# A change to a kernel

A Trainium2 kernel in Tile. Each change is traced through the code before it is run; then its result is given, and at the end why.

## The inputs

From the reference program:

~~~python
D_MODEL = 1024
BATCH = 1
SEQ = 512
DEPTH = 1
DEC_BATCH = 1
DEC_SEQ = 1024
PAST_LEN = 128
MLA_HEADS = 8
QK_NOPE = 128
QK_ROPE = 64
QK_HEAD = QK_NOPE + QK_ROPE
V_HEAD = 128
Q_LORA = 384
KV_LORA = 256
MLA_WIDTH = MLA_HEADS * V_HEAD
ROPE_THETA = 10000.0
Q_BLOCK = 128
SSM_EXPAND = 2
SSM_INNER = SSM_EXPAND * D_MODEL
SSM_HEADDIM = 64
SSM_HEADS = SSM_INNER // SSM_HEADDIM
SSM_GROUPS = 4
SSM_STATE = 128
SSM_CONV_DIM = SSM_INNER + 2 * SSM_GROUPS * SSM_STATE
CONV_WIDTH = 5
CHUNK = 128
EPS = 1e-6
IN_SIZES = (Q_LORA, KV_LORA, QK_ROPE, MLA_WIDTH,
            SSM_INNER, SSM_CONV_DIM, SSM_HEADS, SSM_HEADS,
            D_MODEL, D_MODEL)
N_IN = Q_LORA + KV_LORA + QK_ROPE + MLA_WIDTH + SSM_INNER + SSM_CONV_DIM + 2 * SSM_HEADS + 2 * D_MODEL
kernel_name = 'hybrid_mla_ssd_gated_encoder'
~~~

The reference program's inputs, by name, type and shape:

~~~text
x_prompt: float32 [1, 512, 1024]
x_sample: float32 [1, 1024, 1024]
c_prompt: float32 [1, 1024]
c_sample: float32 [1, 1024]
norm_g: float32 [1, 1024]
w_ada: float32 [1, 1024, 3072]
b_ada: float32 [1, 3072]
w_in: float32 [1, 1024, 8960]
q_a_norm: float32 [1, 384]
w_q_up: float32 [1, 384, 1536]
kv_a_norm: float32 [1, 256]
w_kv_up: float32 [1, 256, 2048]
q_norm: float32 [1, 192]
k_norm: float32 [1, 192]
w_proj_a: float32 [1, 1024, 1024]
conv_w: float32 [1, 5, 3072]
conv_b: float32 [1, 3072]
dt_bias_f: float32 [1, 32]
dt_bias_b: float32 [1, 32]
a_log_f: float32 [1, 32]
a_log_b: float32 [1, 32]
d_f: float32 [1, 32]
d_b: float32 [1, 32]
ssm_norm: float32 [1, 2048]
w_proj_b: float32 [1, 2048, 1024]
w_out: float32 [1, 1024, 1024]
~~~

## The kernel

This version passes the check below. Parts that the changes do not touch are left out, as marked.

~~~python
import numpy as np
import concourse.bass as bass
import concourse.tile as tile
from concourse import bacc as _bacc, mybir
from concourse.bass_utils import run_bass_kernel_spmd
F32 = mybir.dt.float32
F32R = mybir.dt.float32r
U8 = mybir.dt.uint8
AF = mybir.ActivationFunctionType
ALU = mybir.AluOpType
AX = mybir.AxisListType
PSUM = bass.MemoryType.PSUM
DRAM = bass.MemoryType.DRAM
P = 128
T = 1536
W = 512
NW = 3
DM = 1024
KD = 8
H = 8
NOPE = 128
ROPE = 64
QH = 192
G = 4
E = 8
# ... lines 26 to 34 stand in the diff
TH0, LT0, AL0 = 4, 3, 2
KSB, GTB = 2, 1
NCH = 12
EPS = 1e-6
SEQS = ((0, 512), (512, 1024))
COLS = {}
_off = 0
for _n, _c in (("norm_g", 8), ("b_ada", 24), ("q_a", 3), ("kv_a", 2), ("conv_b", 24), ("conv_w", 120),
               ("ssm_norm", 16), ("d_f", 16), ("d_b", 16), ("qn", 1), ("kn", 1)):
    COLS[_n] = (_off, _c)
    _off += _c
NCOLS = _off
BLK_KRDT = 5
BLK_GATE = 6
BLK_Z = 14
# ... lines 50 to 55 left out
def _body(nc, tc, A, O):
    V, S, GP, PE = nc.vector, nc.scalar, nc.gpsimd, nc.tensor
    pools = []
    def pool(name, bufs=1, space=None, side="left"):
        cm = tc.tile_pool(name=name, bufs=bufs, side=side) if space is None else tc.tile_pool(name=name, bufs=bufs, space=space)
# ... lines 61 to 63 left out
    def close(*names):
        for name in names:
            i = max(i for i, (n, _) in enumerate(pools) if n == name)
            pools.pop(i)[1].__exit__(None, None, None)
    def r32(ap):
        return ap.bitcast(F32)
    def sub(out, a, b):
        V.tensor_tensor(out, a, b, op=ALU.subtract)
    def mm3(out, ah, al, bh, bl, first, last):
        PE.matmul(out, lhsT=ah, rhs=bh, start=first, stop=False)
        PE.matmul(out, lhsT=ah, rhs=bl, start=False, stop=False)
        PE.matmul(out, lhsT=al, rhs=bh, start=False, stop=last)
    def rstd(out, ss, n):
        S.activation(out, ss, AF.Ln, bias=epsc, scale=1.0 / n)
        S.activation(out, out, AF.Exp, scale=-0.5)
    const = pool("const")
    dram = pool("dram", space=DRAM)
    cols = const.tile([P, NCOLS], F32, name="cols")
    nc.sync.dma_start(out=cols, in_=A["cols"])
    rows = const.tile([P, 256], F32, name="rows")
    nc.sync.dma_start(out=rows, in_=A["rows"].partition_broadcast(P))
    cmat = const.tile([P, 5, P], F32, name="cmat")
    nc.sync.dma_start(out=cmat, in_=A["cmat"])
    maskb = const.tile([P, P], U8, name="maskb")
    ident, triF, triB, selL, selF = (cmat[:, i, :] for i in range(5))
    V.tensor_scalar(maskb, triF, -1.0, 1.0, op0=ALU.mult, op1=ALU.add)
    ones = const.tile([P, P], F32, name="ones")
# ... lines 91 to 97 stand in the diff
        return cols[:, o:o + n]
    cT = const.tile([P, KD, 2], F32, name="cT")
    nc.sync.dma_start(out=cT, in_=A["cT"])
    sc = const.tile([P, KD, 2], F32, name="sc")
    V.tensor_scalar(cT, cT, 0.5, None, op0=ALU.mult)
    S.activation(sc, cT, AF.Tanh)
    V.scalar_tensor_tensor(sc, sc, 1.0, cT, op0=ALU.add, op1=ALU.mult)
    cwh = const.tile([P, 144], F32, name="cwh")
    V.tensor_scalar(cwh, cols[:, COLS["conv_b"][0]:COLS["conv_b"][0] + 144], 0.5, None, op0=ALU.mult)
    dsum = const.tile([P, 16], F32, name="dsum")
    V.tensor_tensor(dsum, col("d_f", 0, 16), col("d_b", 0, 16), op=ALU.add)
    gqk = const.tile([P, 1], F32, name="gqk")
    V.tensor_tensor(gqk, col("qn"), col("kn"), op=ALU.mult)
    mod = const.tile([P, 2, KD, 2], F32, name="mod")
    gate = const.tile([P, KD, 2], F32, name="gate")
    qcT = [[dram.tile([P, W], F32, name=f"qcT{i}_{w}") for w in range(NW)] for i in range(5)]
    qnT = [[dram.tile([P, W], F32, name=f"qnT{i}_{w}") for w in range(NW)] for i in range(5)]
    krD = dram.tile([P, NCH, ROPE], F32, name="krD")
    sgA = [[dram.tile([P, W], F32, name=f"sgA{i}_{w}") for w in range(NW)] for i in range(8)]
    tga = [[dram.tile([P, W], F32, name=f"tga{i}_{w}") for w in range(NW)] for i in range(8)]
    tgb = [[dram.tile([P, W], F32, name=f"tgb{i}_{w}") for w in range(NW)] for i in range(8)]
    aT = [[dram.tile([P, W], F32, name=f"aT{i}_{w}") for w in range(NW)] for i in range(8)]
# ... lines 120 to 125 stand in the diff
    V.tensor_copy(scH, sc)
    sub(scL, sc, r32(scH))
    hp = pool("hT")
    hH = [hp.tile([P, KD, W], F32R, name=f"hH{w}") for w in range(NW)]
    hL = [hp.tile([P, KD, W], F32R, name=f"hL{w}") for w in range(NW)]
# ... lines 131 to 155 stand in the diff
        xt = p0.tile([P, KD, W], F32, name="xt", bufs=3)
        for q in range(2):
            nc.sync.dma_start(out=xt[:, 4 * q:4 * q + 4, :], in_=A["xT"][w, :, 4 * q:4 * q + 4, :])
        xts.append(xt)
# ... lines 160 to 166 stand in the diff
            else:
                sq = p0.tile([P, W], F32, name="sq", bufs=3)
                S.activation(sq, xt[:, k, :], AF.Square)
                eng.tensor_tensor(ss, ss, sq, op=ALU.add)
        ps = smp.tile([P, W], F32, name="sm")
        PE.matmul(ps, lhsT=ones, rhs=ss, start=True, stop=True)
# ... lines 173 to 198 stand in the diff
    pS = pool("pb", side="right")
    def wsplit(src):
        ws = wp.tile([P, 4, P], F32, name="ws", bufs=WSB)
        nc.sync.dma_start(out=ws, in_=src)
        a = wp.tile([P, 4, P], F32R, name="wh", bufs=3)
        b = wp.tile([P, 4, P], F32R, name="wl", bufs=3)
        S.copy(a, ws)
        sub(b, ws, r32(a))
        return a, b
    def wblock(blk):
        return zip(*(wsplit(A["w_in"][blk, hf]) for hf in range(2)))
    def gate_ada(q):
        ps = smp.tile([2, W], F32, name="sm")
        for k in range(KD):
            wa = p1.tile([P, W], F32, name="raw0", bufs=1)
            nc.sync.dma_start(out=wa, in_=A["w_ada"][k, :, 16 * P + q * W:16 * P + (q + 1) * W])
            hl = p1.tile([P, 2 * W], F32, name="raw1", bufs=1).bitcast(F32R)
            ah, al = hl[:, :W], hl[:, W:]
            S.copy(ah, wa)
            sub(al, wa, r32(ah))
            mm3(ps, scH[:, k, :], scL[:, k, :], ah, al, k == 0, k == KD - 1)
            yield
        row = tmp("ft")
        S.copy(row[:2], ps)
        pt = smp.tile([P, 4, 2], F32, name="sm")
        for m in range(4):
            PE.transpose(out=pt[:, m, :], in_=row[:2, m * P:(m + 1) * P], identity=ident[:2, :2])
        gt = gate[:, 4 * q:4 * q + 4, :]
        V.tensor_tensor(gt, pt, col("b_ada", 16 + 4 * q, 4).unsqueeze(2).broadcast_to([P, 4, 2]), op=ALU.add)
        V.tensor_scalar(gt, gt, 0.5, None, op0=ALU.mult)
    def inproj_steps(blk, evac):
        wh, wl = wblock(blk)
        for w in range(NW):
            ps = mmp.tile([P, W], F32, name="mm")
            for k in range(KD):
                mm3(ps, wh[k // 4][:, k % 4, :], wl[k // 4][:, k % 4, :], hH[w][:, k, :], hL[w][:, k, :], k == 0, k == KD - 1)
            evac(w, ps)
            yield
    def inproj(blk, evac):
# ... lines 238 to 244 stand in the diff
        ws_ = slice(w * W, (w + 1) * W)
        ss = None
        for t in tiles:
            q = tmp("zt")
            S.activation(q, t[:, ws_], AF.Square)
            if ss is None:
                ss = q
            else:
                V.tensor_tensor(ss, ss, q, op=ALU.add)
        ps = smp.tile([P, W], F32, name="sm")
        PE.matmul(ps, lhsT=ones, rhs=ss, start=True, stop=True)
        rs = tmp("zt")
        rstd(rs, ps, n)
        for t, g, d in zip(tiles, gains, dst):
            V.scalar_tensor_tensor(t[:, ws_], t[:, ws_], g, rs, op0=ALU.mult, op1=ALU.mult)
            nc.sync.dma_start(out=d[w], in_=t[:, ws_])
    def norm_qc(w):
        r0 = p1.tile([P, W], F32, name="raw0", bufs=1)
        r1 = p1.tile([P, 2 * W], F32, name="raw1", bufs=1)
        ss, ts = r1[:, :W], (r0, r1[:, W:])
        n = 0
        for js, name in (((3, 4), "kv_a"), ((0, 1, 2), "q_a")):
            for i, j in enumerate(js):
                t, n = ts[n % 2], n + 1
                nc.sync.dma_start(out=t, in_=qcT[j][w])
                if i == 0:
                    S.activation(ss, t, AF.Square)
                else:
                    S.activation(t, t, AF.Square)
                    V.tensor_tensor(ss, ss, t, op=ALU.add)
            ps = smp.tile([P, W], F32, name="sm")
            PE.matmul(ps, lhsT=ones, rhs=ss, start=True, stop=True)
            rstd(ss, ps, len(js) * P)
            for i, j in enumerate(js):
                t, n = ts[n % 2], n + 1
                nc.sync.dma_start(out=t, in_=qcT[j][w])
                V.scalar_tensor_tensor(t, t, col(name, i), ss, op0=ALU.mult, op1=ALU.mult)
                nc.sync.dma_start(out=qnT[j][w], in_=t)
    def evsplit(hi, lo, src):
        S.copy(hi, src)
        sub(lo, src, r32(hi))
    def early():
# ... lines 287 to 289 left out
        krr = p2c.tile([P, NCH, ROPE], F32, name="krr")
        skr = p2c.tile([P, NCH], F32, name="skr")
        ca, cb = chtile(), chtile()
        rope = ca[:, 0:512].rearrange("p (b t r) -> p b t r", b=8, t=2)
        nc.sync.dma_start(out=rope, in_=A["rope"])
        ktab = ca[:, 512:1536].rearrange("p (b t r) -> p b t r", b=8, t=4)
        for tab, ro in ((ktab, 192), (qtab, 128)):
            for j, (tr, g0) in enumerate(((0, 0), (0, 32), (1, 32), (1, 0))):
                V.scalar_tensor_tensor(tab[:, :, j, :], rope[:, :, tr, :], -1.0 if j == 2 else 1.0,
                                       rows[:, ro + g0:ro + g0 + 32].unsqueeze(1).broadcast_to([P, 8, 32]), op0=ALU.mult, op1=ALU.mult)
        kr = cb[:, 0:768].rearrange("p (b r) -> p b r", b=NCH)
        nc.sync.dma_start(out=kr, in_=krD)
        krt = cb[:, 768:1536].rearrange("p (b r) -> p b r", b=NCH)
        kra = p1.tile([P, 2 * W], F32, name="raw1", bufs=1)[:, 0:768].rearrange("p (b r) -> p b r", b=NCH)
        S.activation(krt, kr, AF.Square)
        V.tensor_reduce(skr, krt, axis=AX.X, op=ALU.add)
        for (o, n) in SEQS:
            b0, nb = o // P, n // P
            bb = slice(b0, b0 + nb)
# ... lines 309 to 311 left out
        V.tensor_tensor(krr, kra, krt, op=ALU.add)
# ... lines 313 to 315 left out
    def loadsplit(pl, srcs, w):
        n = 6 if pl is p3 else 1
        hi = pl.tile([P, 4, W], F32R, name="hi", bufs=n)
        lo = pl.tile([P, 4, W], F32R, name="lo", bufs=n)
        for j in range(4):
            sg = pl.tile([P, W], F32, name="sg", bufs=4 if pl is p3 else 2)
# ... lines 322 to 324 left out
    def wq(src):
        ws = p3w.tile([P, 4, P], F32, name="ws", bufs=2)
        nc.sync.dma_start(out=ws, in_=src)
        a = p3w.tile([P, 4, P], F32R, name="wh", bufs=3)
        b = p3w.tile([P, 4, P], F32R, name="wl", bufs=3)
        evsplit(a, b, ws)
# ... lines 331 to 335 left out
    def kv_weights(pl, hd):
        wkh = pl.tile([P, 2, 256], F32R, name="wkh", bufs=1 if pl is p2c else 2)
        wkl = pl.tile([P, 2, 256], F32R, name="wkl", bufs=1 if pl is p2c else 2)
        for k in range(2):
            evsplit(wkh[:, k, :], wkl[:, k, :], stage(A["w_kv"][hd, k], 256))
# ... lines 341 to 351 left out
    inproj(BLK_KRDT, lambda w, ps: S.copy(kd[:, w * W:(w + 1) * W], ps))
    NDT = 2 * G * NCH * E
    ND = G * NCH * E
    c5 = lambda t: t.rearrange("p (d g c e) -> p d g c e", d=2, g=G, c=NCH)
# ... lines 356 to 358 left out
    kr = s2[:, :NDT].rearrange("p (c r) -> p c r", c=NCH)
    dtr = c5(s0[:, :NDT])
    dta = [c5(d0[i // 2][:, (i % 2) * NDT:(i % 2 + 1) * NDT]) for i in range(4)]
    for q in range(3):
        ps = smp.tile([P, 4, P], F32, name="sm")
        for i in range(4):
            c = q * 4 + i
            PE.transpose(out=ps[:, i, :], in_=kd[:, c * P:(c + 1) * P], identity=ident)
        S.copy(kr[:, q * 4:(q + 1) * 4, :], ps[:, :, 0:ROPE])
        for d in range(2):
            V.tensor_tensor(dtr[:, d, :, q * 4:(q + 1) * 4, :],
                            ps[:, :, 64 + 32 * d:96 + 32 * d].rearrange("p c (g e) -> p g c e", g=G),
                            rows[:, 32 * d:32 * d + 32].rearrange("p (g e) -> p g e", g=G).unsqueeze(2).broadcast_to([P, G, 4, E]),
                            op=ALU.add)
    nc.sync.dma_start(out=krD, in_=kr)
    x = fl(dtr)
    u = s0[:, NDT:]
    V.scalar_tensor_tensor(u, x, -1.0, x, op0=ALU.mult, op1=ALU.max)
    S.activation(u, u, AF.Exp, scale=-1.0)
    zz = s1[:, :NDT]
    V.tensor_scalar(zz, u, 2.0, None, op0=ALU.add)
    V.reciprocal(zz, zz)
    V.tensor_tensor(zz, zz, u, op=ALU.mult)
    z2 = u
    V.tensor_tensor(z2, zz, zz, op=ALU.mult)
    pq = s1[:, NDT:]
    V.tensor_scalar(pq, z2, 1.0 / 15.0, None, op0=ALU.mult)
    for cc in (13.0, 11.0, 9.0, 7.0, 5.0, 3.0):
        V.scalar_tensor_tensor(pq, pq, 1.0 / cc, z2, op0=ALU.add, op1=ALU.mult)
    V.scalar_tensor_tensor(pq, pq, 1.0, zz, op0=ALU.add, op1=ALU.mult)
# ... lines 389 to 395 stand in the diff
        for g in range(G):
            V.scalar_tensor_tensor(a[:, d, g], dta[0][:, d, g], -1.0,
                                   ea[:, 32 * d + 8 * g:32 * d + 8 * g + 8].unsqueeze(1).broadcast_to([P, NCH, E]),
                                   op0=ALU.mult, op1=ALU.mult)
    for d, (tri, sel) in enumerate(((triF, selL), (triB, selF))):
        ps = smp.tile([P, ND], F32, name="sm")
        PE.matmul(ps, lhsT=tri, rhs=a[:, d].rearrange("p g c e -> p (g c e)"), start=True, stop=True)
        ac = dta[1][:, d].rearrange("p g c e -> p (g c e)")
        S.copy(ac, ps)
        pl = smp.tile([P, ND], F32, name="sm")
        PE.matmul(pl, lhsT=sel, rhs=ac, start=True, stop=True)
        dc = dta[2][:, d].rearrange("p g c e -> p (g c e)")
        V.tensor_tensor(dc, pl, ac, op=ALU.subtract)
        V.tensor_scalar(dc, dc, 0.0, None, op0=ALU.min)
        S.activation(dc, dc, AF.Exp)
        V.tensor_tensor(dc, dc, dta[0][:, d].rearrange("p g c e -> p (g c e)"), op=ALU.mult)
        S.activation(dta[3][:, d].rearrange("p g c e -> p (g c e)"), pl, AF.Exp)
    for i in range(4):
        nc.sync.dma_start(out=dtD[:, i], in_=dta[i].rearrange("p d g c e -> p d g (c e)"))
    act = s1[:, :NDT].rearrange("p (c r) -> p c r", c=NCH)
    for d in range(2):
        for g in range(G):
            V.tensor_copy(act[:, :, 32 * d + 8 * g:32 * d + 8 * g + 8], dta[1][:, d, g])
# ... lines 419 to 425 stand in the diff
        if kind == "qc":
            def ev(w, ps):
                t = tmp("ft")
                S.copy(t, ps)
                nc.sync.dma_start(out=qcT[i][w], in_=t)
            return inproj_steps(i, ev)
        elif kind == "gate":
            def ev(w, ps):
                t = tmp("ft")
                S.activation(t, ps, AF.Tanh, scale=0.5)
                V.scalar_tensor_tensor(t, t, 1.0, ps, op0=ALU.add, op1=ALU.mult)
                nc.sync.dma_start(out=sgA[i][w], in_=t)
            return inproj_steps(BLK_GATE + i, ev)
        else:
            dst = tga if kind == "ga" else tgb
            def ev(w, ps):
                t = tmp("ft")
                S.activation(t, ps, AF.Tanh, scale=0.5)
# ... lines 444 to 447 left out
    normat = {NORM0 + NORMD * w: w for w in range(NW)}
    def conv_block(blk, out):
        tix = blk - BLK_XS
        raw1 = None
        def ev(w, ps):
            nonlocal raw1
            if w == 0:
                raw = p1.tile([P, W], F32, name="raw0", bufs=1)
                S.copy(raw, ps)
                conv(raw, 0, 512)
            else:
                if w == 1:
                    raw1 = p1.tile([P, 2 * W], F32, name="raw1", bufs=1)
                S.copy(raw1[:, (w - 1) * W:w * W], ps)
                if w == 2:
                    conv(raw1, 512, 1024)
        def conv(raw, o, n):
            acc = out[:, o:o + n]
            S.activation(acc, raw, AF.Identity, bias=cwh[:, tix:tix + 1], scale=cwh[:, 24 + 48 + tix:24 + 48 + tix + 1])
            for k in (1, 3, 0, 4):
                d = k - 2
                lo, hi = max(0, -d), min(n, n - d)
                V.scalar_tensor_tensor(acc[:, lo:hi], raw[:, lo + d:hi + d], cwh[:, 24 + 24 * k + tix:24 + 24 * k + tix + 1],
                                       acc[:, lo:hi], op0=ALU.mult, op1=ALU.add)
            S.activation(raw, acc, AF.Tanh)
            V.scalar_tensor_tensor(acc, raw, 1.0, acc, op0=ALU.add, op1=ALU.mult)
        inproj(blk, ev)
    pending = []
    for g in range(G):
        Bt, Ct = chtile(), chtile()
        xs = [chtile() for _ in range(4)]
        conv_block(BLK_B + g, Bt)
        if PEND == 1:
            for f in pending:
                f()
            pending = []
        conv_block(BLK_C + g, Ct)
        for i in range(4):
            conv_block(BLK_XS + 4 * g + i, xs[i])
# ... lines 487 to 544 stand in the diff
                e0 = u * HH
                ab = pS.tile([P, 2, HH, P], F32, name="ab", bufs=3)
                for d in range(2):
                    r0 = 32 * d + 8 * g + e0
                    nc.sync.dma_start(out=ab[:, d], in_=arD[c][r0:r0 + HH, :].partition_broadcast(P))
                cs = pS.tile([P, 2, HH, P], F32, name="cs", bufs=LAG + 2)
                S.activation(cs, ab, AF.Exp)
# ... lines 552 to 558 stand in the diff
                GP.tensor_tensor(wt, wt, t1, op=ALU.add)
                V.copy_predicated(ab[:, 0], maskb.unsqueeze(1).broadcast_to([P, HH, P]), ab[:, 1])
                S.activation(ab[:, 0], ab[:, 0], AF.Exp)
                V.tensor_tensor(wt, ab[:, 0], wt, op=ALU.mult)
                V.tensor_tensor(cs.rearrange("p d h l -> p (d h) l"), cs.rearrange("p d h l -> p (d h) l"),
                                Ct[:, cs_].unsqueeze(1).broadcast_to([P, 2 * HH, P]), op=ALU.mult)
                stt[c, u] = (wt, cs)
            def products(c, u):
                e0 = u * HH
                wt, cs = stt.pop((c, u))
                if u == 0:
                    stt[c]["py"] = yp.tile([P, 4, P], F32, name="py")
                py = stt[c]["py"]
                steps = [0] + ([1] if c > c0 else []) + ([2] if c < c1 - 1 else [])
                for pr in range(HH // 2):
                    for step in steps:
# ... lines 575 to 590 stand in the diff
            nu = E // HH
            us = [(c, u) for c in range(c0, c1) for u in range(nu)]
            for i in range(len(us) + LAG):
                if i < len(us):
                    c, u = us[i]
                    if u == 0:
                        head(c)
                    chain(c, u)
                if i >= LAG:
                    c, u = us[i - LAG]
                    products(c, u)
                    if u == nu - 1:
                        tail(c)
                yield
        def filling():
            for i in range(cuts[g], cuts[g + 1]):
                yield from filler(*fillers[i])
                if i in normat:
                    norm_qc(normat[i])
        fill = filling()
        due = 0.0
        def feed(n):
            nonlocal due
            due += n
            while due >= 1:
                due -= 1
                next(fill, None)
        for _ in prepass(*SEQS[0]):
            feed(RP)
        pre = prepass(*SEQS[1])
# ... lines 621 to 631 stand in the diff
            close("pb")
            early()
        ada_steps = gate_ada(g) if g < 2 else iter(())
        for i in range(4):
            def zev(w, ps, i=i):
                ws_ = slice(w * W, (w + 1) * W)
                t = tmp("zt")
                S.activation(t, ps, AF.Tanh, scale=0.5)
                V.scalar_tensor_tensor(t, t, 1.0, ps, op0=ALU.add, op1=ALU.mult)
                V.scalar_tensor_tensor(xs[i][:, ws_], t, 0.5, xs[i][:, ws_], op0=ALU.mult, op1=ALU.mult)
            for _ in inproj_steps(BLK_Z + 4 * g + i, zev):
                next(ada_steps, None)
        for w in range(NW):
            pending.append(lambda xs=xs, g=g, w=w: rms_cols(xs, [col("ssm_norm", 4 * g + i) for i in range(4)], 512, w, yT[4 * g:4 * g + 4]))
        if PEND == 0 or g == G - 1:
# ... lines 647 to 649 left out
    for f in fillers[cuts[G]:]:
        for _ in filler(*f):
            pass
    close("p1", "yp", "smp", "mmp", "wp", "hT")
# ... lines 654 to 657 left out
    def merge(*lists):
# ... lines 659 to 661 left out
        for _, _, _, f in sorted(out, key=lambda x: x[:3]):
            f()
    QR, KV, PT = {}, {}, {}
    def q_raw(si, pr, w):
        st = {}
        def start():
            if w == 0:
                wqh = p2.tile([P, 3, 384], F32R, name="wqh", bufs=1)
                wql = p2.tile([P, 3, 384], F32R, name="wql", bufs=1)
                for k in range(3):
                    evsplit(wqh[:, k, :], wql[:, k, :], stage(A["w_q"][pr, k], 384))
# ... lines 673 to 678 left out
        def block(b):
            qh, ql = QC[si, w]
            wqh, wql = QR[si, pr, "w"]
            bs = slice(b * P, (b + 1) * P)
            ps = spp.tile([P, W], F32, name="sp")
            for k in range(3):
                mm3(ps[:, :384], qh[:, k, bs], ql[:, k, bs], wqh[:, k, :], wql[:, k, :], k == 0, k == 2)
            S.copy(st["qrw"][:, b], ps[:, 0:256].rearrange("p (h d) -> p h d", h=2))
            sq = p2.tile([P, 2, QH], F32, name="sq", bufs=2)
            S.activation(sq[:, :, :P], ps[:, 0:256].rearrange("p (h d) -> p h d", h=2), AF.Square)
            S.activation(sq[:, :, P:], ps[:, 256:384].rearrange("p (h d) -> p h d", h=2), AF.Square)
            V.tensor_reduce(st["ssq"][:, b, :], sq, axis=AX.X, op=ALU.add)
# ... lines 691 to 693 left out
            V.tensor_tensor(qy[:, b], qv, qtab[:, tb, 0:2, :].rearrange("p t r -> p (t r)").unsqueeze(1).broadcast_to([P, 2, ROPE]), op=ALU.mult)
            V.tensor_tensor(qx[:, b, :, 0:32], qv[:, :, 32:64], qtab[:, tb, 2, :].unsqueeze(1).broadcast_to([P, 2, 32]), op=ALU.mult)
            V.tensor_tensor(qx[:, b, :, 32:64], qv[:, :, 0:32], qtab[:, tb, 3, :].unsqueeze(1).broadcast_to([P, 2, 32]), op=ALU.mult)
        def finish():
            for d in range(2):
                GP.tensor_tensor(st["qrr"].rearrange("p b h d -> p (b h) d")[:, :, 64 * d:64 * d + 64],
                                 st["qy"].rearrange("p b h r -> p (b h) r"), st["qx"].rearrange("p b h r -> p (b h) r"), op=ALU.add)
            rq = p2.tile([P, 4, 2], F32, name="rq", bufs=4)
            rqn = p2.tile([P, 4, 2], F32, name="rqn", bufs=4)
            V.tensor_scalar(st["ssq"], st["ssq"], QH * EPS, None, op0=ALU.add)
            GP.tensor_tensor(rq, st["ssq"], half[:, 0:8].rearrange("p (b h) -> p b h", h=2), op=ALU.pow)
# ... lines 705 to 707 left out
    def kv_prep(si, hd):
# ... lines 709 to 714 left out
        for w in range(n // W):
            st = {}
            def half_window(w, b2, st):
# ... lines 718 to 725 left out
                for b in range(2):
                    bs = slice((b2 * 2 + b) * P, (b2 * 2 + b + 1) * P)
                    for k in range(2):
                        mm3(ps[:, b], qh[:, 3 + k, bs], ql[:, 3 + k, bs], wkh[:, k, :], wkl[:, k, :], k == 0, k == 1)
                bb = slice(b2 * 2, b2 * 2 + 2)
                S.copy(st["krw"][:, bb], ps[:, :, 0:P])
                sq = p2.tile([P, 2, QH], F32, name="sq", bufs=2)
                S.activation(sq[:, :, :P], ps[:, :, 0:P], AF.Square)
                V.tensor_reduce(st["ssk"][:, bb], sq[:, :, :P], axis=AX.X, op=ALU.add)
                S.copy(st["vh"][:, bb], ps[:, :, P:])
                sub(st["vl"][:, bb], ps[:, :, P:], r32(st["vh"][:, bb]))
            def scale(w, st):
                rk = p2.tile([P, 4], F32, name="rk", bufs=2)
                bw = slice(o // P + w * 4, o // P + w * 4 + 4)
                V.tensor_tensor(st["ssk"], st["ssk"], skr[:, bw], op=ALU.add)
                V.tensor_scalar(st["ssk"], st["ssk"], 1.0 / QH, EPS, op0=ALU.mult, op1=ALU.add)
                GP.tensor_tensor(rk, st["ssk"], half[:, 0:4], op=ALU.pow)
                rkb = rk.unsqueeze(2).broadcast_to([P, 4, P])
                GP.tensor_tensor(st["krw"], st["krw"], rkb, op=ALU.mult)
                st["ks"] = p2.tile([P, 4, P], F32, name="ks", bufs=KSB)
                for d in range(2):
                    GP.tensor_tensor(st["ks"][:, :, 64 * d:64 * d + 64], krr[:, bw], rk.unsqueeze(2).broadcast_to([P, 4, ROPE]), op=ALU.mult)
            def turn_n(w, st):
# ... lines 749 to 751 left out
                for b in range(4):
                    PE.transpose(out=pn[:, b * P:(b + 1) * P], in_=st["krw"][:, b], identity=ident)
                evsplit(kh, kl, pn)
                st["k"] = (kh, kl)
            def turn_r(w, st):
                kx = p2.tile([P, W], F32R, name="kx", bufs=4)
                pk = spp.tile([P, W], F32, name="sp")
                for b in range(4):
                    PE.transpose(out=pk[:, b * P:(b + 1) * P], in_=st["ks"][:, b], identity=ident)
                S.copy(kx, pk)
                sub(kx[64:128], pk[64:128], r32(kx[64:128]))
                KV[si, hd, w] = (*st["k"], kx, st["vh"], st["vl"])
            th += [lambda w=w, st=st: half_window(w, 0, st), lambda w=w, st=st: half_window(w, 1, st), lambda w=w, st=st: scale(w, st)]
            late += [lambda w=w, st=st: turn_n(w, st), lambda w=w, st=st: turn_r(w, st)]
        return th, late
    def scores(u):
# ... lines 768 to 771 left out
        st = {}
        def turn_n():
# ... lines 774 to 777 left out
            for b in range(4):
                PE.transpose(out=pn[:, b * P:(b + 1) * P], in_=qrw[:, b, h], identity=ident)
            S.activation(nh, pn, AF.Copy, scale=gqk)
            V.scalar_tensor_tensor(nl, pn, gqk, r32(nh), op0=ALU.mult, op1=ALU.subtract)
            st["n"] = (nh, nl)
        def turn_r():
# ... lines 784 to 787 left out
            for b in range(4):
                PE.transpose(out=pk[:, b * P:(b + 1) * P], in_=qrr[:, b, h], identity=ident)
            S.copy(xh, pk)
            sub(xl, pk[0:64], r32(xh[0:64]))
            st["x"] = (xh, xl)
            PT[u] = []
        def block(b):
            (nh, nl), (xh, xl) = st["n"], st["x"]
            rq, rqn = QR[si, hd // 2, w][2:]
            bs = slice(b * P, (b + 1) * P)
            sm = p2.tile([P, 8], F32, name="smx", bufs=8)
            sps = []
            for k in range(nw):
                out = spp.tile([P, W], F32, name="sp")
                kh, kl, kx = KV[si, hd, k][:3]
                PE.matmul(out, lhsT=nh[:, bs], rhs=kh, start=True, stop=False)
                PE.matmul(out, lhsT=nh[:, bs], rhs=kl, start=False, stop=False)
                PE.matmul(out, lhsT=nl[:, bs], rhs=kh, start=False, stop=False)
                PE.matmul(out, lhsT=xh[:, bs], rhs=kx, start=False, stop=False)
                PE.matmul(out, lhsT=xl[:, bs], rhs=kx[0:64], start=False, stop=True)
                V.reduce_max(sm[:, k:k + 1], out, axis=AX.X)
                sps.append(out)
            if nw == 2:
                V.scalar_tensor_tensor(sm[:, 2:3], sm[:, 0:1], sm[:, 1:2], rqn[:, b, h:h + 1], op0=ALU.max, op1=ALU.mult)
            else:
                V.tensor_tensor(sm[:, 2:3], sm[:, 0:1], rqn[:, b, h:h + 1], op=ALU.mult)
            pp = [p2.tile([P, W], F32, name="pp", bufs=PPB) for _ in range(nw)]
            for k in range(nw):
                S.activation(pp[k], sps[k], AF.Exp, bias=sm[:, 2:3], scale=rq[:, b, h:h + 1], accum_out=sm[:, 3 + k:4 + k])
            if nw == 2:
                V.tensor_tensor(sm[:, 3:4], sm[:, 3:4], sm[:, 4:5], op=ALU.add)
            V.reciprocal(sm[:, 5:6], sm[:, 3:4])
            for k in range(nw):
                V.tensor_scalar(pp[k], pp[k], sm[:, 5:6], None, op0=ALU.mult)
            PT[u].append(pp)
        return [turn_n, turn_r], [lambda b=b: block(b) for b in range(4)]
    def values(u):
# ... lines 825 to 827 left out
        st = {}
        def block(sbk):
# ... lines 830 to 834 left out
            for b in range(4):
                PE.transpose(out=tp[:, b * P:(b + 1) * P], in_=PT[u][b][sbk // 4][:, sbk % 4 * P:(sbk % 4 + 1) * P], identity=ident)
# ... lines 837 to 840 left out
            mm3(st["po"], vh[:, sbk % 4, :], vl[:, sbk % 4, :], ph, pl, sbk == 0, sbk == nb - 1)
# ... lines 842 to 847 left out
    first = -TH0
    extra = {i: [[], []] for i in range(first, len(units))}
    def prep(i, *fs):
        extra[max(i, first)][0] += fs
    pth, plate = zip(*(kv_prep(0, hd) for hd in range(H)))
    for hd in range(1, H):
        th, late = pth[hd], plate[hd]
        i = max(first, hd - TH0)
# ... lines 856 to 859 left out
        extra[max(first, hd - LT0)][1 if LT0 < TH0 else 0] += late
# ... lines 861 to 882 left out
    for i in range(first, len(units)):
# ... lines 884 to 894 left out
        if i == last:
# ... lines 896 to 898 left out
            w0 = wq(A["w_pb"][0, 0])
    close("p2", "pop", "tpp", "spp")
    mmp = pool("mm3", bufs=6, space=PSUM)
    p3 = pool("p3")
    acc = [p3.tile([P, KD, W], F32, name=f"acc{w}") for w in range(NW)]
    def product(ps, ws, ys, ks):
        for k in ks:
            (wh, wl), (yh, yl) = ws[k // 4], ys[k // 4]
            mm3(ps, wh[:, k % 4, :], wl[:, k % 4, :], yh[:, k % 4, :], yl[:, k % 4, :], k == ks[0], k == ks[-1])
    ys = [y0]
    for sweep in ((0,), (1, 2)):
        for m in range(8):
            ww = wq(A["w_pb"][0, m]) if sweep[0] or m else w0
            for w in sweep:
                ps = mmp.tile([P, W], F32, name="mm")
                product(ps, [ww], [ys[w]], range(4))
                S.copy(acc[w][:, m, :], ps)
            if sweep == (0,) and m < 2:
                ys.append(loadsplit(p3, yT[0:4], m + 1))
    for kq in range(1, 4):
        ys = [loadsplit(p3, yT[4 * kq:4 * kq + 4], w) for w in range(NW)]
        for m in range(8):
            ww = wq(A["w_pb"][kq, m])
            for w in range(NW):
                ps = mmp.tile([P, W], F32, name="mm")
                product(ps, [ww], [ys[w]], range(4))
                V.tensor_tensor(acc[w][:, m, :], acc[w][:, m, :], ps, op=ALU.add)
                if kq == 3:
                    t = p3.tile([P, W], F32, name="tg", bufs=4)
                    nc.sync.dma_start(out=t, in_=tgb[m][w])
                    V.scalar_tensor_tensor(acc[w][:, m, :], t, 1.0, acc[w][:, m, :], op0=ALU.add, op1=ALU.mult)
    for kq in range(2):
        ys = [loadsplit(p3, aT[4 * kq:4 * kq + 4], w) for w in range(NW)]
        for m in range(8):
            ww = wq(A["w_pa"][kq, m])
            for w in range(NW):
                ps = mmp.tile([P, W], F32, name="mm")
# ... lines 936 to 938 left out
                V.scalar_tensor_tensor(t, t, 1.0, ps, op0=ALU.add, op1=ALU.mult)
                V.tensor_tensor(acc[w][:, m, :], acc[w][:, m, :], t, op=ALU.add)
    mg = []
    for w in range(NW):
# ... lines 943 to 948 left out
    for m in range(8):
        ww = [wq(A["w_out"][q, m]) for q in range(2)]
        for w in range(NW):
            s = 0 if w == 0 else 1
            ps = mmp.tile([P, W], F32, name="mm")
            product(ps, ww, mg[2 * w:2 * w + 2], range(8))
            t = p3.tile([P, W], F32, name="tg", bufs=4)
            nc.sync.dma_start(out=t, in_=A["xT"][w, :, m, :])
# ... lines 957 to 959 left out
def _rope_tables():
    half = ROPE // 2
# ... lines 962 to 965 left out
def _constants():
    i = np.arange(P)
    ident = np.eye(P, dtype=np.float32)
# ... lines 969 to 976 left out
def _layout(d):
    d = {k: np.asarray(v) for k, v in d.items()}
    col = lambda v: v.reshape(-1, P).T
    cw = d["conv_w"][0]
    cols = np.concatenate([
# ... lines 982 to 990 left out
    w_ada = d["w_ada"][0].reshape(KD, P, 3 * DM)
    wi = d["w_in"][0]
    order = np.concatenate([wi[:, 0:640], wi[:, 640:704], wi[:, 6848:6912], wi[:, 704:1728], wi[:, 1728:3776],
# ... lines 994 to 1003 left out
def kernel(**inputs):
    arrays = _layout(inputs)
    nc = _bacc.Bacc("TRN2", target_bir_lowering=False, num_devices=1)
    A = {k: nc.dram_tensor(k, v.shape, mybir.dt.from_np(v.dtype), kind="ExternalInput").ap() for k, v in arrays.items()}
# ... lines 1008 to 1015 left out
~~~

## The check

Each version is built for the chip and then run in the instruction-level simulator with its race detector on. The run must end, and the outputs must be finite and agree with the reference within bounds. A version can fail by a data race, a semaphore race, a deadlock, NaN or inf, wrong values, a read of memory that it has not written, or a refusal by the build. The simulator fills memory that was never written with NaN and refuses most reads of bytes that still belong to an earlier tile. Tile gives a tile its slot at its first write; tiles of one tag take their slots in the order in which the code first writes them, while other ready work may be reordered; a deadlock over slots is found when the kernel is built.

## Change 1, to the kernel above

~~~diff
--- before.py
+++ after.py
@@ -26,9 +26,18 @@
 HH = 2
 PPB = 14
 RP = 0
-RM = 0.5
+RM0, RM1 = 0.6, 0.5
 LAG = 1
 WSB = 2
+SBB = 1
+XPB = 1
+T1B = 1
+TMPB = 1
+STB = 1
+MODV = ["ABABABAB"] * 3
+NV = (0, 1)
+ORDER = "l0 n0 l1 n1 a0 l2 m00 m10 a1 n2 m01 m11 m20 m21"
+POOLSUB = ()
 HEAD = 0
 PEND = 0
 NORM0, NORMD = 8, 2
@@ -91,7 +100,7 @@
     V.memset(ones, 1.0)
     epsc = const.tile([P, 1], F32, name="epsc")
     V.memset(epsc, EPS)
-    half = const.tile([P, 64], F32, name="half")
+    half = const.tile([P, 8], F32, name="half")
     V.memset(half, -0.5)
     def col(name, i=0, n=1):
         o = COLS[name][0] + i
@@ -120,6 +129,7 @@
     yT = [[dram.tile([P, W], F32, name=f"yT{i}_{w}") for w in range(NW)] for i in range(16)]
     arD = [dram.tile([64, P], F32, name=f"arD{c}") for c in range(NCH)]
     dtD = dram.tile([P, 4, 2, G, NCH * E], F32, name="dtD")
+    xbD = [[dram.tile([P, W + P], F32, name=f"xbD{g}_{c}") for c in range(NCH)] for g in range(G)]
     sbD = [[dram.tile([P, W], F32, name=f"sbD{g}_{c}") for c in range(NCH)] for g in range(G)]
     scH = const.tile([P, KD, 2], F32R, name="scH")
     scL = const.tile([P, KD, 2], F32R, name="scL")
@@ -131,25 +141,6 @@
     wp = pool("wp")
     mmp = pool("mmp", bufs=3, space=PSUM)
     smp = pool("smp", bufs=3, space=PSUM)
-    def ada(p0, m0, nm, psum):
-        nq = nm // 4
-        pss = [psum() for _ in range(nq)]
-        for k in range(KD):
-            for q in range(nq):
-                wa = p0.tile([P, W], F32, name="wa", bufs=6)
-                nc.sync.dma_start(out=wa, in_=A["w_ada"][k, :, m0 * P + q * W:m0 * P + (q + 1) * W])
-                ah = p0.tile([P, W], F32R, name="wah", bufs=3)
-                al = p0.tile([P, W], F32R, name="wal", bufs=3)
-                S.copy(ah, wa)
-                sub(al, wa, r32(ah))
-                mm3(pss[q], scH[:, k, :], scL[:, k, :], ah, al, k == 0, k == KD - 1)
-        pt = smp.tile([P, nm, 2], F32, name="sm")
-        for q in range(nq):
-            row = p0.tile([P, W], F32, name="sq", bufs=3)
-            S.copy(row[:2], pss[q])
-            for m in range(4):
-                PE.transpose(out=pt[:, 4 * q + m, :], in_=row[:2, m * P:(m + 1) * P], identity=ident[:2, :2])
-        return pt
     p0 = pool("p0")
     xts = []
     def load_x(w):
@@ -160,7 +151,7 @@
     def norm_x(w):
         xt = xts[w]
         ss = p0.tile([P, W], F32, name="ss", bufs=2)
-        eng = V if w == 0 else GP
+        eng = V if w in NV else GP
         for k in range(KD):
             if k == 0:
                 S.activation(ss, xt[:, k, :], AF.Square)
@@ -173,26 +164,38 @@
         rs = p0.tile([P, W], F32, name="rs", bufs=1)
         rstd(rs, ps, DM)
         V.tensor_tensor(xt, xt, rs.unsqueeze(1).broadcast_to([P, KD, W]), op=ALU.mult)
-    load_x(0)
-    norm_x(0)
-    order = iter([mmp.tile([2, W], F32, name="mm") for _ in range(3)] + [smp.tile([2, W], F32, name="sm")])
-    ps = ada(p0, 0, 16, lambda: next(order))
-    ba = COLS["b_ada"][0]
-    V.tensor_tensor(mod[:, 1], ps[:, 8:16, :], cols[:, ba + 8:ba + 16].unsqueeze(2).broadcast_to([P, 8, 2]), op=ALU.add)
-    V.scalar_tensor_tensor(mod[:, 1], mod[:, 1], 1.0, col("norm_g", 0, 8).unsqueeze(2).broadcast_to([P, 8, 2]),
-                           op0=ALU.add, op1=ALU.mult)
-    V.tensor_tensor(mod[:, 0], ps[:, 0:8, :], cols[:, ba:ba + 8].unsqueeze(2).broadcast_to([P, 8, 2]), op=ALU.add)
-    load_x(1)
-    load_x(2)
-    for w in range(NW):
+    def ada(hf):
+        pss = [mmp.tile([2, W], F32, name="mm") for _ in range(2)]
+        for k in range(KD):
+            for j in range(2):
+                o = (8 * j + 4 * hf) * P
+                wa = p0.tile([P, W], F32, name="wa", bufs=8)
+                nc.sync.dma_start(out=wa, in_=A["w_ada"][k, :, o:o + W])
+                PE.matmul(pss[j], lhsT=sc[:, k, :], rhs=wa, start=k == 0, stop=k == KD - 1)
+        pt = smp.tile([P, 2, 4, 2], F32, name="sm")
+        for j in range(2):
+            row = p0.tile([P, W], F32, name="row", bufs=2)
+            S.copy(row[:2], pss[j])
+            for m in range(4):
+                PE.transpose(out=pt[:, j, m, :], in_=row[:2, m * P:(m + 1) * P], identity=ident[:2, :2])
+        kk = slice(4 * hf, 4 * hf + 4)
+        b4 = lambda name, i: col(name, i + 4 * hf, 4).unsqueeze(2).broadcast_to([P, 4, 2])
+        V.tensor_tensor(mod[:, 1, kk], pt[:, 1], b4("b_ada", 8), op=ALU.add)
+        V.scalar_tensor_tensor(mod[:, 1, kk], mod[:, 1, kk], 1.0, b4("norm_g", 0), op0=ALU.add, op1=ALU.mult)
+        V.tensor_tensor(mod[:, 0, kk], pt[:, 0], b4("b_ada", 0), op=ALU.add)
+    def modulate(w, hf):
         xt = xts[w]
         s = 0 if w == 0 else 1
-        if w:
-            norm_x(w)
-        for k in range(KD):
-            S.activation(xt[:, k, :], xt[:, k, :], AF.Identity, bias=mod[:, 0, k, s:s + 1], scale=mod[:, 1, k, s:s + 1])
-            V.tensor_copy(hH[w][:, k, :], xt[:, k, :])
-            sub(hL[w][:, k, :], xt[:, k, :], r32(hH[w][:, k, :]))
+        for k in range(4 * hf, 4 * hf + 4):
+            if MODV[w][k] == "A":
+                S.activation(xt[:, k, :], xt[:, k, :], AF.Identity, bias=mod[:, 0, k, s:s + 1], scale=mod[:, 1, k, s:s + 1])
+                V.tensor_copy(hH[w][:, k, :], xt[:, k, :])
+            else:
+                V.tensor_scalar(xt[:, k, :], xt[:, k, :], mod[:, 1, k, s:s + 1], mod[:, 0, k, s:s + 1], op0=ALU.mult, op1=ALU.add)
+                S.copy(hH[w][:, k, :], xt[:, k, :])
+            (GP if (w, k) in POOLSUB else V).tensor_tensor(hL[w][:, k, :], xt[:, k, :], r32(hH[w][:, k, :]), op=ALU.subtract)
+    for op in ORDER.split():
+        dict(l=load_x, n=norm_x, a=ada, m=modulate)[op[0]](*map(int, op[1:]))
     close("p0")
     yp = pool("yp", bufs=2, space=PSUM)
     p1 = pool("p1")
@@ -238,7 +241,7 @@
         for _ in inproj_steps(blk, evac):
             pass
     def tmp(name="tmp"):
-        return (pS if name == "tmp" else p1).tile([P, W], F32, name=name, bufs=2)
+        return (pS if name == "tmp" else p1).tile([P, W], F32, name=name, bufs=TMPB if name == "tmp" else 2)
     def chtile():
         return p1.tile([P, T], F32, name="ch", bufs=6)
     def rms_cols(tiles, gains, n, w, dst):
@@ -389,7 +392,7 @@
     V.tensor_scalar(x, x, 0.0, None, op0=ALU.max)
     dt = fl(dta[0])
     V.scalar_tensor_tensor(dt, pq, 2.0, x, op0=ALU.mult, op1=ALU.add)
-    ea = pS.tile([P, P], F32, name="bt", bufs=2)[:, 0:64]
+    ea = pS.tile([P, 2, P], F32, name="cu", bufs=2)[:, 0, 0:64]
     S.activation(ea, rows[:, 64:128], AF.Exp)
     a = c5(s2[:, NDT:])
     for d in range(2):
@@ -419,7 +422,7 @@
     for c in range(NCH):
         ps = smp.tile([64, P], F32, name="sm")
         PE.transpose(out=ps, in_=act[:, c, :], identity=ident)
-        ar = pS.tile([P, P], F32, name="bt", bufs=2)[0:64]
+        ar = pS.tile([P, 2, P], F32, name="cu", bufs=2)[0:64, 0]
         S.copy(ar, ps)
         nc.sync.dma_start(out=arD[c], in_=ar)
     def filler(kind, i):
@@ -487,58 +490,69 @@
         dg = pS.tile([P, 4, 2, NCH, E], F32, name="dg", bufs=1)
         nc.sync.dma_start(out=dg.rearrange("p f d c e -> p f d (c e)"), in_=dtD[:, :, :, g, :])
         dt_, ac_, dd_, cd_ = (dg[:, i] for i in range(4))
-        def tok(c):
+        def tok(c, name, bufs):
             cs_ = slice(c * P, (c + 1) * P)
             px = smp.tile([P, W], F32, name="sm")
             for i in range(4):
                 PE.transpose(out=px[:, i * P:(i + 1) * P], in_=xs[i][:, cs_], identity=ident)
             pb = smp.tile([P, P], F32, name="sm")
             PE.transpose(out=pb, in_=Bt[:, cs_], identity=ident)
-            bt = pS.tile([P, P], F32, name="bt", bufs=2)
-            S.copy(bt, pb)
-            return px, bt
+            xb = pS.tile([P, W + P], F32, name=name, bufs=bufs)
+            S.copy(xb[:, :W], px)
+            S.copy(xb[:, W:], pb)
+            return xb
         def weighted(px, d, c):
             xd = tmp()
             V.tensor_tensor(xd.rearrange("p (e q) -> p e q", e=E), px.rearrange("p (e q) -> p e q", e=E),
                             dd_[:, d, c, :].unsqueeze(2).broadcast_to([P, E, 64]), op=ALU.mult)
             return xd
-        def advance(st, ps, d, c, first):
-            if first:
-                S.copy(st, ps)
+        def advance(st, ps, d, c, new):
+            if st is None:
+                S.copy(new, ps)
             else:
-                V.tensor_tensor(st.rearrange("p (e q) -> p e q", e=E), st.rearrange("p (e q) -> p e q", e=E),
+                V.tensor_tensor(new.rearrange("p (e q) -> p e q", e=E), st.rearrange("p (e q) -> p e q", e=E),
                                 cd_[:, d, c, :].unsqueeze(2).broadcast_to([P, E, 64]), op=ALU.mult)
-                V.tensor_tensor(st, st, ps, op=ALU.add)
+                V.tensor_tensor(new, new, ps, op=ALU.add)
+            return new
         def prepass(o, n):
             c0, c1 = o // P, (o + n) // P
-            st = pS.tile([P, W], F32, name="stb", bufs=1)
+            st = None
             for c in range(c1 - 1, c0, -1):
-                px, bt = tok(c)
-                xd = weighted(px, 1, c)
+                xb = tok(c, "xp", XPB)
+                nc.sync.dma_start(out=xbD[g][c], in_=xb)
+                xd = weighted(xb[:, :W], 1, c)
                 ps = smp.tile([P, W], F32, name="sm")
-                PE.matmul(ps, lhsT=bt, rhs=xd, start=True, stop=True)
-                advance(st, ps, 1, c, c == c1 - 1)
+                PE.matmul(ps, lhsT=xb[:, W:], rhs=xd, start=True, stop=True)
+                st = advance(st, ps, 1, c, pS.tile([P, W], F32, name="stb", bufs=STB))
                 nc.sync.dma_start(out=sbD[g][c - 1], in_=st)
                 yield
         def mainpass(o, n):
             c0, c1 = o // P, (o + n) // P
             stt = {}
-            sf = pS.tile([P, W], F32, name="stf", bufs=1)
+            sf = [None]
             def head(c):
                 cs_ = slice(c * P, (c + 1) * P)
-                px, bt = tok(c)
-                xt = pS.tile([P, W], F32, name="xt", bufs=2)
-                S.copy(xt, px)
+                if c == c0:
+                    xb = tok(c, "xb", 2)
+                else:
+                    xb = pS.tile([P, W + P], F32, name="xb", bufs=2)
+                    nc.sync.dma_start(out=xb, in_=xbD[g][c])
+                xt, bt = xb[:, :W], xb[:, W:]
                 sb = None
                 if c < c1 - 1:
-                    sb = pS.tile([P, W], F32, name="sb", bufs=2)
+                    sb = pS.tile([P, W], F32, name="sb", bufs=SBB)
                     nc.sync.dma_start(out=sb, in_=sbD[g][c])
                 pc = smp.tile([P, P], F32, name="sm")
                 PE.matmul(pc, lhsT=Bt[:, cs_], rhs=Ct[:, cs_], start=True, stop=True)
                 cu = pS.tile([P, 2, P], F32, name="cu", bufs=2)
                 V.tensor_tensor(cu[:, 0, :], pc, triF, op=ALU.mult)
                 V.tensor_tensor(cu[:, 1, :], pc, triB, op=ALU.mult)
-                stt[c] = dict(bt=bt, xt=xt, sb=sb, cu=cu)
+                stt[c] = dict(xt=xt, sf=sf[0], sb=sb, cu=cu)
+                if c < c1 - 1:
+                    xd = weighted(xt, 0, c)
+                    ps = smp.tile([P, W], F32, name="sm")
+                    PE.matmul(ps, lhsT=bt, rhs=xd, start=True, stop=True)
+                    sf[0] = advance(sf[0], ps, 0, c, pS.tile([P, W], F32, name="stf", bufs=2))
             def chain(c, u):
                 cs_ = slice(c * P, (c + 1) * P)
                 cu = stt[c]["cu"]
@@ -552,7 +566,7 @@
                 V.tensor_tensor(ab[:, 0], ab[:, 0], ac_[:, 0, c, e0:e0 + HH].unsqueeze(2).broadcast_to([P, HH, P]), op=ALU.subtract)
                 GP.tensor_tensor(ab[:, 1], ab[:, 1], ac_[:, 1, c, e0:e0 + HH].unsqueeze(2).broadcast_to([P, HH, P]), op=ALU.subtract)
                 wt = pS.tile([P, HH, P], F32, name="wt", bufs=LAG + 2)
-                t1 = pS.tile([P, HH, P], F32, name="t1", bufs=2)
+                t1 = pS.tile([P, HH, P], F32, name="t1", bufs=T1B)
                 for d, t in enumerate((wt, t1)):
                     GP.tensor_tensor(t, cu[:, d, :].unsqueeze(1).broadcast_to([P, HH, P]),
                                      dt_[:, d, c, e0:e0 + HH].unsqueeze(2).broadcast_to([P, HH, P]), op=ALU.mult)
@@ -575,16 +589,11 @@
                         for j in range(2):
                             e = pr * 2 + j
                             fe = slice((e0 + e) * 64, (e0 + e) * 64 + 64)
-                            lh = (stt[c]["xt"], sf, stt[c]["sb"])[step][:, fe]
+                            lh = (stt[c]["xt"], stt[c]["sf"], stt[c]["sb"])[step][:, fe]
                             rh = (wt[:, e, :], cs[:, 0, e, :], cs[:, 1, e, :])[step]
                             PE.matmul(py[j * 64:j * 64 + 64, (e0 + e) // 2, :], lhsT=lh, rhs=rh, start=step == 0, stop=step == steps[-1])
             def tail(c):
                 cs_ = slice(c * P, (c + 1) * P)
-                if c < c1 - 1:
-                    xd = weighted(stt[c]["xt"], 0, c)
-                    ps = smp.tile([P, W], F32, name="sm")
-                    PE.matmul(ps, lhsT=stt[c]["bt"], rhs=xd, start=True, stop=True)
-                    advance(sf, ps, 0, c, c == c0)
                 for i in range(4):
                     V.scalar_tensor_tensor(xs[i][:, cs_], xs[i][:, cs_], dsum[:, 4 * g + i:4 * g + i + 1], stt[c]["py"][:, i, :],
                                            op0=ALU.mult, op1=ALU.add)
@@ -621,11 +630,11 @@
         for i, _ in enumerate(mainpass(*SEQS[0])):
             if i % 2:
                 next(pre, None)
-            feed(RM)
+            feed(RM0)
         for _ in pre:
             pass
         for _ in mainpass(*SEQS[1]):
-            feed(RM)
+            feed(RM1)
         for _ in fill:
             pass
         if g == G - 1:
~~~

### Trace

1. Hunks in order.
 - Constants: RM splits into RM0/RM1. New SBB, XPB, T1B, TMPB, STB are all 1; MODV, NV, ORDER and POOLSUB are new.
 - `half` shrinks to [P, 8].
 - DRAM tiles `xbD[g][c]`, [P, 640], are added.
 - The old `ada` goes. `norm_x` chooses its engine by `NV`. New `ada(hf)` uses `mmp` tag "mm", `smp` tag "sm", and p0 tags "wa" (8) and "row" (2). `modulate(w, hf)` and the ORDER driver are new.
 - `tmp` drops to one slot for tag "tmp".
 - `ea` and `ar` move from tag "bt" to tag "cu".
 - `tok` evacuates to one tile "xp" or "xb". `advance` writes a new tile instead of updating in place. "stb" has STB slots, "stf" has 2, "sb" has SBB, "t1" has T1B.
 - The forward state update moves from `tail` to `head`; `products` reads `stt[c]["sf"]`.
 - The feeds use RM0 and RM1.

2. `half`: the printed readers are `half[:, 0:8]` (8 columns) and `half[:, 0:4]`. Both fit in 8. Readers in left-out lines, if there are any, cannot be judged.

3. ORDER, by hand. `l0` calls load_x(0) and appends xts[0]; `n0` uses it. `l1 n1` does the same for window 1. `a0` is ada(0); `l2` appends xts[2]; `m00 m10` are modulate(0,0) and modulate(1,0). Then come `a1`, `n2`, `m01 m11 m20 m21`. Is any `mod` column read before its write? modulate(·,0) reads k 0..3, written by ada(0) through `kk = slice(0, 4)`. modulate(·,1) reads k 4..7, after ada(1). n2 precedes m20. All 24 (w, k) pairs of hH and hL are written, and xt has 3 slots for 3 windows.

4. `ada` indices. For hf=1, j=1, `o = 12*128`, chunks 12..15, with bias `col("b_ada", 12, 4)`. These are scale chunks 8..15 as before, and j=0 covers shift chunks 0..7. The operands are F32 `sc` [P, 2] and F32 `wa` [P, 512]; the output is [2, 512] fp32, one full bank. The two groups lie in separate "mm" tiles, so neither start flag clears the other's bits. The two calls take 4 "mm" tiles over 3 slots; the first two are released by `S.copy(row[:2], pss[j])`, which stands before ada(1). The transposes write disjoint columns of one "sm" bank and nothing accumulates there. Full fp32 replaces the split product, so precision does not suffer.

5. `modulate` branch "B": `V.tensor_scalar(..., mod[:, 1, k, ...], mod[:, 0, k, ...], op0=mult, op1=add)` gives x*scale+shift. The two [P,1] scalars share fp32, as the Trainium skill on Vector scalar operands requires. `S.copy` rounds into hH and the subtraction reads it afterwards. Branch "A" is the old form. POOLSUB is empty, so the GP choice never occurs. Values agree.

6. Space. p0 loses wa/wah/wal at 12 x 2 KiB and gains wa 16 + row 4 KiB. In pb the old bt 1, xt 4, sb 4, stb 2, stf 2, t1 2, tmp 4 make 19 KiB. The new xp 2.5, xb 5, sb 2, stb 2, stf 4, t1 1, tmp 2 make 18.5 KiB. There is no growth.

7. `ea` is [P, 64] inside a "cu" tile and `ar` is [64, P] from `[0:64, 0]`. Both match their readers: the column slices by 8, and `arD[c]` of [64, P]. The tile shape equals that of the later "cu" users, and two slots rotate after each `ar` store.

8. `xbD`. In sequence 0 (c0=0, c1=4) prepass writes c = 3, 2, 1. head(0) takes `tok(c, "xb", 2)` and heads 1, 2, 3 load xbD. In sequence 1, c0=4, c1=12, prepass writes 11..5 and head(4) calls tok. Every loaded tile was written, and the leftover `for _ in pre: pass` finishes before mainpass of sequence 1. Columns 0..511 hold x and 512..639 hold B on both sides.

9. "stb" with STB = 1. Does a new state tile get a slot while the old one is still read? The call is `st = advance(st, ps, 1, c, pS.tile([P, W], F32, name="stb", bufs=STB))`.
 - Trip c=3: st is None, so `S.copy(new, ps)` is the first write of stb#1, which takes the only slot. The DMA to sbD[g][2] reads it.
 - Trip c=2: st = stb#1 and new = stb#2. The first write of stb#2 is `V.tensor_tensor(new..., st..., cd_..., op=ALU.mult)`, and that same instruction reads stb#1.
 - stb#2 needs the slot, so stb#1 must be released first. That release depends on all accessors of stb#1, this multiply among them. The multiply cannot be scheduled without its slot.
 The instruction waits on itself. The old code updated `st` in place in one tile, so it had no such edge.

10. Could reordering open the cycle? No. Both ends are a single instruction, and no other work frees stb#1. It stands in the first group's `for _ in prepass(*SEQS[0])`, with c running 3, 2, 1, so the second trip always exists. RP=0 does not matter, since the generator is run fully. The condition is independent of data.

11. "stf" with 2 slots, for contrast. head(0) writes S1 by copy. head(1) multiplies S1 into S2, using the second slot. head(2) writes S3, which needs S1 released; the readers of S1 are head(1)'s multiply and products(1, 0..3). At i=8, head(2) is emitted before products(1,3), but those matmuls need only wt and cs from chain(1,3) and the xt, sf and sb in stt[1], all already emitted, and py(1), already held. They can run ahead of the blocked Vector multiply, so S1 is freed. Two slots suffice here, as the source and the destination differ.

12. "sb" with one slot: head(2)'s load waits for products(1,3) in the same way, and nothing feeding those products comes from sb(2). "tmp" with one slot: xd is written, then read by one matmul whose "sm" bank is free once earlier evacuations run. "xp" with one slot: its readers are the store, the multiply and the matmul, all of the same trip and all before the next `S.copy(xb[:, :W], px)`. "t1" with one slot is written and consumed within one chain call. None of these writes its successor while reading itself.

13. In `products`, step 1 enters only for c > c0, where `stt[c]["sf"]` is a tile; at c0 the None is in the tuple but never indexed. `tail` loses only the moved update.

14. Weighing. Step 9 is certain on every schedule and is met when the slots are assigned in the build, before any simulated access. No refusal over operands or space, and no race, was found ahead of it. The forecast is that the build finds a deadlock over the single "stb" slot at the second trip of the first prepass.

Verdict before the run: it deadlocks (chance of passing: 3 in 100).

### Result

The version deadlocked.

~~~text
DeadlockException: Deadlock detected!
Tile dg_4912 (needed by I-4913, InstDMACopy from kernel.py::491) is waiting for a slot of tag 'dg' (without tag= or offset=, a tile's tag is its name) of pool 'pb' (bufs=1); all of that tag's slots are held by dg_1588.
Tile stb_1623 (needed by I-1624, InstTensorTensor from kernel.py::513) is waiting for a slot of tag 'stb' (without tag= or offset=, a tile's tag is its name) of pool 'pb' (bufs=1); all of that tag's slots are held by stb_1605.
Tile raw0_3844 (needed by I-3845, InstDMACopy from kernel.py::217) is waiting for a slot of tag 'raw0' (without tag= or offset=, a tile's tag is its name) of pool 'p1' (bufs=1); all of that tag's slots are held by raw0_3807.
Tile xb_2064 (needed by I-2065, InstDMACopy from kernel.py::539) is waiting for a slot of tag 'xb' (without tag= or offset=, a tile's tag is its name) of pool 'pb' (bufs=2); all of that tag's slots are held by xb_1653, xb_1851.
Tile raw1_3809 (needed by I-3810, InstTensorCopy from kernel.py::220) is waiting for a slot of tag 'raw1' (without tag= or offset=, a tile's tag is its name) of pool 'p1' (bufs=1); all of that tag's slots are held by raw1_3772.
Tile cs_1787 (needed by I-1788, InstActivation from kernel.py::565) is waiting for a slot of tag 'cs' (without tag= or offset=, a tile's tag is its name) of pool 'pb' (bufs=3); all of that tag's slots are held by cs_1672, cs_1688, cs_1767.
Tile sm_1804 (needed by I-1805, InstMatmult from kernel.py::497) is waiting for a slot of tag 'sm' (without tag= or offset=, a tile's tag is its name) of pool 'smp' (bufs=3); all of that tag's slots are held by sm_1621, sm_1640, sm_1719.
Tile ab_1961 (needed by I-1962, InstDMACopy from kernel.py::563) is waiting for a slot of tag 'ab' (without tag= or offset=, a tile's tag is its name) of pool 'pb' (bufs=3); all of that tag's slots are held by ab_1784, ab_1867, ab_1891.
[cut]
~~~

## Trying a fix

Step 9 found it: stb_1623, needed by InstTensorTensor I-1624, waits for the only 'stb' slot of pool 'pb' (bufs=1), held by stb_1605, which that multiply reads. The message is cut. Updating the backward state in place needs no second slot; 'stf' already has two.

~~~diff
--- before.py
+++ after.py
@@ -524,5 +524,5 @@
                 ps = smp.tile([P, W], F32, name="sm")
                 PE.matmul(ps, lhsT=xb[:, W:], rhs=xd, start=True, stop=True)
-                st = advance(st, ps, 1, c, pS.tile([P, W], F32, name="stb", bufs=STB))
+                st = advance(st, ps, 1, c, pS.tile([P, W], F32, name="stb", bufs=STB) if st is None else st)
                 nc.sync.dma_start(out=sbD[g][c - 1], in_=st)
                 yield
~~~

Each prepass now claims one 'stb' tile, and the multiply writes where it reads, as the earlier kernel did, after the preceding store to sbD has read it. The slot passes to sequence 1 after the last store. No space is added, whereas STB = 2 would cost 2 KiB. The remaining risk is a hidden fault in the single-slot 'sb', 'xp' or 'tmp' rotation; their releases rest only on work that can already proceed, so passing is likely. Chance of passing: 86 in 100.

The patched version passed the check.

The run bears out the cause and shows no second fault, in the slots or the values, that the check can find; the patched version was not run on a chip. The patch cures the fault. It gives up the backward half of the old-tile, new-tile update: each multiply into `st` waits for the preceding store to `sbD`, which a second slot would have avoided. `stf` keeps its two tiles.

## Why change 1 failed

The deciding rule is Tile's slot rule, and the message agrees with it: a slot is assigned at a tile's first write, and it is freed only when every accessor of its previous tile is done. An instruction that reads the old tile and makes the first write of a new tile of the same tag therefore needs two slots. Before the change, `advance` wrote back into `st`, one tile per prepass, so one slot was enough.

On a chip. The build stops while the instructions are being ordered, so no program exists and nothing reaches a chip.

The trace in hindsight. The forecast was right, and step 9 decided it. Step 10 rightly found no order that avoids the wait. The recounts hold: 19 and 18.5 KiB in step 6, and i = 8 for `head(2)` in step 11.

The first build stopped before it could test steps 11 and 12. The patched version keeps two slots for `stf` and one each for `sb`, `tmp`, `xp` and `t1`, and it passed, so those steps are borne out. It also keeps `half` at 8 columns, which settles what step 2 left open about readers in left-out lines.

To carry over. When an in-place update becomes old tile in, new tile out under one tag, check whether any use of the old tile is the first write of the new one or has to wait for it; if so, a tag with one slot deadlocks on the second trip.
